# A change to a kernel

A Trainium2 kernel in Tile. Each change is traced through the code before it is run; then its result is given, and at the end why.

## The inputs

From the reference program:

~~~python
D_MODEL = 1024
BATCH = 1
SEQ = 256
DEPTH = 1
GDN_HEADS = 8
GDN_DK = 128
GDN_DV = 128
GDN_CONV = 4
CHUNK = 64
SC_WIDTH = D_MODEL
SC_CONV = 3
D_FF_RAW = (8 * D_MODEL + 2) // 3
D_FF = (D_FF_RAW + 255) // 256 * 256
EPS = 1e-6
N_MOD = 6
QK_W = GDN_HEADS * GDN_DK
V_W = GDN_HEADS * GDN_DV
QKV_W = 2 * QK_W + V_W
Q_OFF = 0
K_OFF = Q_OFF + QK_W
V_OFF = K_OFF + QK_W
Z_OFF = V_OFF + V_W
A_OFF = Z_OFF + V_W
BETA_OFF = A_OFF + GDN_HEADS
SCB_OFF = BETA_OFF + GDN_HEADS
SCC_OFF = SCB_OFF + SC_WIDTH
SCX_OFF = SCC_OFF + SC_WIDTH
GA_OFF = SCX_OFF + SC_WIDTH
GB_OFF = GA_OFF + D_MODEL
IN_COLS = GB_OFF + D_MODEL
N_HEADS = 16
HEAD_DIM = D_MODEL // N_HEADS
D_FF_2 = ((8 * D_MODEL // 3 + 255) // 256) * 256
CONV_WIDTH = 3
N_MIXERS = 2
MOBA_BLOCK = 256
MOBA_TOPK = 3
MOBA_QCHUNK = 32
SB_QBLOCK = 128
REL_BUCKETS = 32
REL_MAX_DIST = 128
NORM_EPS = 1e-6
NEG = -1e30
_drawn_inputs = setup_inputs
def setup_inputs(seed=0):
    out = dict(first_inputs(seed))
    for name, value in second_inputs(seed + 1).items():
        if name != "x":
            out[name + "_2"] = value
    return out
def setup_inputs(seed=0):
    import zlib
    import numpy as np
    out = dict(_drawn_inputs(seed))
    spreads = {}
    factors = {'norm1_w': 6.663,
     'gdn_a_log': 2.777,
     'gdn_norm_w': 8.0,
     'norm2_w': 8.0,
     'normf_w': 2.704,
     'attn_norm_2': 6.297,
     'ffn_norm_2': 4.148,
     'conv_b_2': 4.265,
     'final_norm_2': 2.905}
    for name, (base, spread) in spreads.items():
        noise = np.random.default_rng([zlib.crc32(name.encode()), seed]).standard_normal(out[name].shape)
        drawn = base * np.exp(spread * noise) if base else spread * noise
        out[name] = jnp.asarray(drawn.astype(out[name].dtype))
    for name, factor in factors.items():
        out[name] = (out[name] * factor).astype(out[name].dtype)
    return out
~~~

## The kernel

This version passes the check below. Parts that the changes do not touch are left out, as marked.

~~~python
import math
from collections import deque
from contextlib import ExitStack
import numpy as np
import concourse.bass as bass
import concourse.tile as tile
from concourse import mybir
from concourse._compat import with_exitstack
F32 = mybir.dt.float32
F32R = mybir.dt.float32r
AF = mybir.ActivationFunctionType
OP = mybir.AluOpType
AX = mybir.AxisListType
P = 128
D = 1024
S = 256
KT = D // P
FF = 2816
NF = FF // P
GH = 8
NH = 16
DH = 64
EPS = 1e-6
NEG = -1e30
RAW = 4
SPL = 5
LAG = 4
HOP = 2
DEFER = 8
LEVELS = (2, 4, 8, 16, 32, 64)
C_ID, C_M1, C_LV = 0, 128, 256
C_W0 = C_LV + len(LEVELS) * P
C_W1, C_W2, C_W3, C_TRI, C_NEG = (C_W0 + i * P for i in range(1, 6))
C_ALL = C_NEG + P
def shape_constants():
    t = np.arange(P)
    same = (t[:, None] // 64) == (t[None, :] // 64)
    c = np.zeros((P, C_ALL), np.float32)
    c[:, C_ID:C_ID + P] = np.eye(P)
    first = t < 64
    le = t[:, None] <= t[None, :]
# ... lines 42 to 59 left out
def body(ctx, tc, a, out):
    nc = tc.nc
    V, A, G, PE, SY = nc.vector, nc.scalar, nc.gpsimd, nc.tensor, nc.sync
    cst = ctx.enter_context(tc.tile_pool(name="cst", bufs=1))
    slot = ctx.enter_context(tc.tile_pool(name="slot", bufs=1))
    rawp = ctx.enter_context(tc.tile_pool(name="rawp", bufs=RAW))
    splp = ctx.enter_context(tc.tile_pool(name="splp", bufs=SPL))
    wk = ctx.enter_context(tc.tile_pool(name="wk", bufs=2))
    psm = ctx.enter_context(tc.tile_pool(name="psm", bufs=1, space=bass.MemoryType.PSUM))
    pss = ctx.enter_context(tc.tile_pool(name="pss", bufs=1, space=bass.MemoryType.PSUM))
    drp = ctx.enter_context(tc.tile_pool(name="drp", bufs=1, space=bass.MemoryType.DRAM))
    ctx.enter_context(tc.manual_schedule())
    gens, done, clock = [], set(), [0]
    postq, dq, lows = [], deque(), deque()
    mmfree = deque(range(4))
    def start(g, delay=1):
        gens.append([g, clock[0] + delay])
    def tick_posts():
        fresh = 0
        for p in list(postq):
# ... lines 80 to 89 left out
            except StopIteration:
                postq.remove(p)
    def tick(n=2, posts=True):
        clock[0] += 1
        if posts and dq:
            dq.popleft()()
        if posts:
            tick_posts()
        m = 0
        for g in list(gens):
            if g[1] <= clock[0]:
                try:
                    d = next(g[0])
                except StopIteration:
                    gens.remove(g)
                    continue
                if d is None:
                    d = 2
                if d == 0:
                    g[1] = clock[0] + 1
                    continue
                g[1] = clock[0] + d
                m += 1
                if m >= n:
                    break
    def wait_gens(*keys):
        wait_for(*keys, posts=False)
    def wait_for(*keys, posts=True):
        n = 0
        while not all(k in done for k in keys):
            tick(99, posts)
            n += 1
            assert n < 5000, (keys, done)
    freeb = deque(range(4))
    def bank():
        i = freeb.popleft()
        return i, pss.tile([P, 512], F32, name=f"sd{i}", tag=f"sd{i}", bufs=1)
    def rsqrt(o, i):
        G.tensor_tensor(o, i, nhalf[:, :i.shape[-1]], OP.pow)
    xtok = []
    for t in range(2):
        xt = rawp.tile([P, 2048], F32, name="raw", tag="raw")
        SY.dma_start(xt[:, :D], a["x"][0, t * P:(t + 1) * P, :])
        xtok.append(xt)
    cn = cst.tile([P, C_W0], F32, name="cn")
    A.dma_start(cn, a["const"][:, :C_W0])
    ce = slot.tile([P, C_ALL - C_W0], F32, name="ce", tag="K")
    G.dma_start(ce, a["const"][:, C_W0:])
    ident = cn[:, C_ID:C_ID + P]
    va = slot.tile([P, P], F32, name="va", tag="B")
    vb = slot.tile([P, P], F32, name="vb", tag="C")
    vc = slot.tile([P, P], F32, name="vc", tag="F")
    vd = slot.tile([P, P], F32, name="vd", tag="G")
    for v in (va, vb, vc, vd):
        V.memset(v, 0.0)
    def rows(dst, r0, src, q):
        n = src.shape[0] // P
        q.dma_start(dst[r0:r0 + n, :], src.rearrange("(r c) -> r c", c=P))
    rows(va, 104, a["c"][0], A)
    rows(va, 0, a["b_ada"][0], A)
    rows(va, 48, a["b_ada_f"], G)
    rows(va, 64, a["norm1_w"][0], A)
    rows(va, 72, a["norm2_w"][0], G)
    rows(va, 80, a["normf_w"], G)
    rows(va, 88, a["attn_norm_2"][0], G)
    rows(va, 96, a["ffn_norm_2"][0], G)
    for j in range(4):
        rows(vb, j * 24, a["gdn_conv_w"][0, j], G)
    for j in range(3):
        rows(vb, 96 + j * 8, a["sc_conv_w"][0, j], G)
    for j in range(2):
        rows(vc, j * 44, a["conv_w_2"][0, j], G)
    rows(vd, 0, a["conv_w_2"][0, 2], G)
    rows(vd, 44, a["conv_b_2"][0], G)
    rows(vc, 88, a["gdn_norm_w"][0], G)
    G.dma_start(vd[96:112, 0:32], a["rel_bias_2"])
    hp = cst.tile([P, 2, GH], F32, name="hp")
    for j, n in enumerate(("gdn_a_log", "gdn_dt_bias")):
        src = a[n]
        G.dma_start(hp[:, j, :], bass.AP(tensor=src.tensor, offset=src.offset, ap=[[0, P], [1, GH]]))
    nhalf = cst.tile([P, 32], F32, name="nhalf")
    V.memset(nhalf, -0.5)
    ones = cst.tile([P, 1], F32, name="ones")
    V.memset(ones, 1.0)
    colA = cst.tile([P, P], F32, name="colA")
    colB = cst.tile([P, P], F32, name="colB")
    colC = cst.tile([P, P], F32, name="colC")
    colD = cst.tile([P, P], F32, name="colD")
    cact = cst.tile([P, KT], F32, name="cact")
    mod = cst.tile([P, 8, KT], F32, name="mod")
    a1 = cst.tile([P, KT], F32, name="a1")
    a2 = cst.tile([P, KT], F32, name="a2")
    cf = cst.tile([P, KT], F32, name="cf")
    cfa = cst.tile([P, KT], F32, name="cfa")
    sha = cst.tile([P, KT], F32, name="sha")
    SH1, SC1, G1, SH2, SC2, G2, SHF, SCF = range(8)
    chunks, events, mms = [], [], []
    st = dict(load=0, ev=0, xload=2)
    state = {}
    def load_chunks(upto):
        while st["load"] < min(upto, len(chunks)):
            ch = chunks[st["load"]]
            t = rawp.tile([P, 2048], F32, name="raw", tag="raw")
            n, c = ch["n"], ch["c"]
            v = t[:, :n * c].rearrange("p (k c) -> p k c", c=c)
            SY.dma_start(v, ch["src"])
            ch["v"] = v
            st["load"] += 1
    def chunk(src2d, k0, nk, c0, nc_):
        chunks.append(dict(src=src2d[k0 * P:(k0 + nk) * P, c0:c0 + nc_].rearrange("(k p) c -> p k c", p=P),
                           n=nk, c=nc_))
        return len(chunks) - 1
    units = []
    def unit(ci, off, nk, mov, post, ncols=P, acc=None, width=S, key=None, need=(), pneed=()):
        u = dict(ci=ci, off=off, nk=nk, mov=mov, post=post, ncols=ncols, acc=acc, width=width, key=key,
                 need=need, pneed=pneed, idx=len(units), split=False)
        units.append(u)
        events.append(("w", ci, u))
        return u
    def ada_event(ci, fn):
        events.append(("a", ci, fn))
    def emit_event():
        kind, ci, e = events[st["ev"]]
        load_chunks(ci + 1)
        raw = chunks[ci]["v"]
        st["ev"] += 1
        last = st["ev"] == len(events) or events[st["ev"]][1] != ci
        if kind == "w":
            u = e
            n, w = u["nk"], u["ncols"]
            while lows:
                lows.popleft()()
            hi = splp.tile([P, KT, P], F32R, name="whi", tag="whi")
            lo = splp.tile([P, KT, P], F32R, name="wlo", tag="wlo")
            r = raw[:, :, u["off"]:u["off"] + w]
            A.activation(hi[:, :n, :w], r, AF.Copy)
            u["hi"], u["lo"] = hi, lo
            def low():
                V.tensor_tensor(lo[:, :n, :w], r, hi[:, :n, :w].bitcast(F32), OP.subtract)
                u["split"] = True
                if last:
                    load_chunks(ci + 1 + RAW)
            lows.append(low)
        else:
            while lows:
                lows.popleft()()
            dq.append(lambda: e(raw, 0))
            def second():
                e(raw, 1)
                if last:
                    load_chunks(ci + 1 + RAW)
            dq.append(second)
    def consume(uidx):
        while st["ev"] < len(events):
            kind, ci, e = events[st["ev"]]
            if kind == "w" and e["idx"] > uidx:
                return
            emit_event()
    accs_ = {}
    def acc_tile(v):
        if v in (SC1, SHF):
            accs_["t"] = slot.tile([P, D], F32, name="acc", tag="E")
        return accs_["t"]
    def ada_chunk(v, j):
        src = a["w_ada"][0] if v < 6 else a["w_ada_f"]
        ci = chunk(src, 2 * j, 2, (v if v < 6 else v - 6) * D, D)
        def go(raw, i):
            k = 2 * j + i
            if k == 0:
                if "ada" in state:
                    wait_gens(("mod", state["ada"]))
                state["ada"] = v
                acc = acc_tile(v)
                V.tensor_scalar(acc, raw[:, 0, :], cact[:, 0:1], None, op0=OP.mult)
            else:
                acc = accs_["t"]
                V.scalar_tensor_tensor(acc, raw[:, i, :], cact[:, k:k + 1], acc, op0=OP.mult, op1=OP.add)
            if k == KT - 1:
                start(ada_finish(v), 1 if v in (SC1, SH1) else 6)
        ada_event(ci, go)
# ... lines 270 to 273 left out
        acc = accs_["t"]
# ... lines 275 to 293 left out
    def take(tag):
        i = room[tag].popleft()
        t = wk.tile([P, S], F32, name=f"{tag}{i}", tag=f"{tag}{i}", bufs=1)
        owner[id(t)] = (t, tag, i)
        return t
    def give(t):
        _, tag, i = owner.pop(id(t))
        room[tag].append(i)
    def space(tag, n=1):
        while len(room[tag]) < n:
            yield 0
    def scratch():
        return wk.tile([P, P], F32, name="junk", tag="junk", bufs=1)
    def split_to(hi, lo, src):
        A.activation(hi, src, AF.Copy)
        V.tensor_tensor(lo, src, hi.bitcast(F32), OP.subtract)
    def mov_of(hi, lo, ext=False, k0=0):
        def f(k):
            h = hi[:, k0 + k]
            return (h, h[:, :S], lo[:, k0 + k]) if ext else (h, h, lo[:, k0 + k])
        return f
    presum = cst.tile([P, S], F32, name="presum")
    def rms_rows(dst, key):
# ... lines 317 to 321 left out
        m = wk.tile([P, 2], F32, name="rm", tag="rm")
        V.tensor_scalar(m, b[:, :2], 1.0 / D, EPS, op0=OP.mult, op1=OP.add)
        r = wk.tile([P, 2], F32, name="rr", tag="rr")
# ... lines 325 to 331 left out
    def ext_cols(tile_hi, col):
        A.activation(tile_hi[:, :, S], col, AF.Copy)
        V.tensor_tensor(tile_hi[:, :, S + 1], col, tile_hi[:, :, S].bitcast(F32), OP.subtract)
    xT = slot.tile([P, KT, S], F32, name="xT", tag="A")
    h1h = slot.tile([P, KT, S], F32R, name="h1h", tag="B")
    h1l = slot.tile([P, KT, S], F32R, name="h1l", tag="C")
    w_in = a["w_in"][0]
    h1 = mov_of(h1h, h1l)
    Q0, K0, V0, Z0, AB0, SCB0, SCC0, SCX0, GA0, GB0 = 0, 1024, 2048, 3072, 4096, 4112, 5136, 6160, 7184, 8208
    gD = slot.tile([P, GH, 384], F32, name="gD", tag="D")
    gb = cst.tile([P, 2, GH], F32, name="gbeta")
    gg = cst.tile([P, 2, GH], F32, name="gg")
    bias = cst.tile([P, 6, GH], F32, name="gbias")
    def post_ab(ps, rel):
        t = slot.tile([P, S], F32, name="abT", tag="AK")
        V.memset(t, 0.0)
        A.activation(t[:16], ps[:16, :S], AF.Copy)
        rel()
        start(gdn_gates(t), 2)
        yield
    def gdn_gates(t):
# ... lines 353 to 355 left out
        w = cst.tile([P, 12, 2, GH], F32, name="gw")
# ... lines 357 to 364 left out
        V.tensor_scalar(bm, bt, 0.0, None, op0=OP.min)
        A.activation(e, n, AF.Exp, scale=-1.0)
        A.activation(bn, bn, AF.Exp, scale=-1.0)
        A.activation(bm, bm, AF.Exp)
        A.activation(hp[:, 0], hp[:, 0], AF.Exp)
        V.tensor_scalar(u, e, 1.0, None, op0=OP.add)
        A.activation(l, u, AF.Ln)
        V.tensor_scalar(q, u, 1.0, None, op0=OP.is_equal)
# ... lines 373 to 378 left out
        V.scalar_tensor_tensor(l, x, 0.0, l, op0=OP.max, op1=OP.add)
        V.scalar_tensor_tensor(gg, l, -1.0, hp[:, 0:1, :].to_broadcast([P, 2, GH]), op0=OP.mult, op1=OP.mult)
        V.tensor_scalar(bn, bn, 1.0, None, op0=OP.add)
# ... lines 382 to 387 left out
        W = [ce[:, o - C_W0:o - C_W0 + P] for o in (C_W0, C_W1, C_W2, C_W3)]
# ... lines 389 to 396 left out
        for h in range(GH):
# ... lines 398 to 403 left out
            for o, r, j, m in ((0, 0, 0, 0), (64, 64, 1, 64), (256, 128, 4, 0), (320, 192, 5, 64)):
                V.scalar_tensor_tensor(gD[:, h, o:o + 64], b[:, r:r + 64], bias[:, j, h:h + 1], neg[:, m:m + 64],
                                       op0=OP.add, op1=OP.min)
            for o, j in ((128, 2), (192, 3)):
                A.activation(gD[:, h, o:o + 64], b[:, o:o + 64], AF.Exp, bias=bias[:, j, h:h + 1])
            freeb.append(i)
            dv = gD[:, h].rearrange("p (g c) -> p g c", c=P)[:, 0:3:2, :]
# ... lines 411 to 413 left out
    sch = slot.tile([P, KT, S], F32R, name="sch", tag="F")
    scl = slot.tile([P, KT, S], F32R, name="scl", tag="G")
    ctiles, stiles = {}, {}
    def conv_rest(acc_, src, taps):
        for s_, w in taps:
            V.scalar_tensor_tensor(acc_[:, s_:], src[:, :S - s_], w, acc_[:, s_:], op0=OP.mult, op1=OP.add)
    def post_c(j):
        def f(ps, rel):
            yield from space("ct")
            ctiles[j] = take("ct")
            A.activation(ctiles[j], ps[:, :S], AF.Copy)
            rel()
            yield
        return f
    def post_x(j):
        def f(ps, rel):
            yield from space("gx")
            g_ = take("gx")
            ct = ctiles.pop(j)
            V.tensor_tensor(g_, ps[:, :S], ct, OP.mult)
            give(ct)
            rel()
            yield
            yield from space("cv")
            c_ = take("cv")
            w = [colB[:, 96 + i * 8 + j:97 + i * 8 + j] for i in range(3)]
            A.activation(c_, g_, AF.Copy, scale=w[2])
            yield
            conv_rest(c_, g_, ((1, w[1]), (2, w[0])))
            give(g_)
            stiles[j] = c_
            done.add(("sx", j))
            yield
        return f
    def put_split(hi, lo, src, key):
        A.activation(hi, src, AF.Copy)
        yield
        V.tensor_tensor(lo, src, hi.bitcast(F32), OP.subtract)
        done.add(key)
        yield
    def post_b(j):
        def f(ps, rel):
            while ("sx", j) not in done:
                yield
            c_ = stiles.pop(j)
            V.tensor_tensor(c_, ps[:, :S], c_, OP.mult)
            rel()
            yield
            yield from put_split(sch[:, j], scl[:, j], c_, ("sc", j))
            give(c_)
        return f
    KQ = []
    vsl = []
    zg = {}
    ssk = cst.tile([P, GH, 2], F32, name="ssk")
    rk = cst.tile([P, GH, 2], F32, name="rk")
    wsc = cst.tile([P, GH, 2], F32, name="wsc")
    irk = cst.tile([P, GH, 2], F32, name="irk")
    ssq = cst.tile([P, GH, 2], F32, name="ssq")
    def conv4_silu(ps, rel, dst, blk):
        yield from space("cv")
        c_ = take("cv")
        w = [colB[:, i * 24 + blk:i * 24 + blk + 1] for i in range(4)]
        A.activation(c_, ps[:, :S], AF.Copy, scale=w[3])
        yield
        conv_rest(c_, ps, ((1, w[2]), (2, w[1]), (3, w[0])))
        rel()
        yield
        A.activation(dst, c_, AF.Silu)
        give(c_)
    def post_k(h):
        def f(ps, rel):
            if h % 4 == 0:
                KQ.append(slot.tile([P, 4, 512], F32, name=f"KQ{h // 4}", tag="HI"[h // 4]))
            yield from conv4_silu(ps, rel, KQ[h // 4][:, h % 4, 0:S], 8 + h)
            start(gdn_k(h), 5)
            yield
        return f
    def post_q(h):
        def f(ps, rel):
            yield from conv4_silu(ps, rel, KQ[h // 4][:, h % 4, S:2 * S], h)
            start(gdn_q(h), 4)
            yield
        return f
    def post_v(h):
        def f(ps, rel):
            if h == 0:
                vsl.append(slot.tile([P, 2, GH, P], F32, name="vs", tag="J"))
            yield from space("gx")
            t = take("gx")
            yield from conv4_silu(ps, rel, t, 16 + h)
            start(gdn_v(h, t), 5)
            yield
        return f
    def post_z(j):
        def f(ps, rel):
            if j == 0:
                zg["z"] = slot.tile([P, KT, S], F32, name="zT", tag="K")
            A.activation(zg["z"][:, j], ps[:, :S], AF.Silu)
            rel()
            done.add(("z", j))
            yield
        return f
    def post_gb(j):
        def f(ps, rel):
            if j == 0:
                zg["b"] = slot.tile([P, KT, S], F32, name="gbT", tag="L")
            A.activation(zg["b"][:, j], ps[:, :S], AF.Sigmoid)
            rel()
            yield
        return f
    def pair_products(b, h, off):
        k_ = KQ[h // 4][:, h % 4]
        PE.matmul(b[:, 0:256], k_[:, 0:P], k_[:, off:off + 256], start=True, stop=True)
        PE.matmul(b[:, 256:384], k_[:, P:2 * P], k_[:, off + P:off + 256], start=True, stop=True)
    def decayed(dst, b, h):
        V.scalar_tensor_tensor(dst[:, 0:256], b[:, 0:256], wsc[:, h, 0:1], gD[:, h, 0:256], op0=OP.mult, op1=OP.mult)
        V.scalar_tensor_tensor(dst[:, 256:384], b[:, 256:384], wsc[:, h, 1:2], gD[:, h, 256:384],
                               op0=OP.mult, op1=OP.mult)
    def gdn_k(h):
        while not freeb or "D" not in done:
            yield 0
        if "AK" not in state:
            state["AK"] = slot.tile([P, GH, 384], F32, name="AK", tag="AK")
        AK = state["AK"]
# ... lines 539 to 586 left out
    def inverse(g):
        s_ = g % 2
# ... lines 589 to 591 left out
        AK, U = state["AK"], state["U"]
        T = state["TX"][:, s_].rearrange("p (m c) -> p m c", c=P)
        X = state["TX"][:, 2 + s_].rearrange("p (m c) -> p m c", c=P)
        Ug = U[:, g].rearrange("p (m c) -> p m c", c=P)
        blk = [(2 * g + m // 2, 256 * (m % 2)) for m in range(4)]
        AV = AK[:, 2 * g:2 * g + 2, :].rearrange("p h (k c) -> p h k c", c=P)[:, :, 0:3:2, :]
# ... lines 598 to 602 left out
        def get():
            while not freeb:
                yield 0
# ... lines 606 to 652 left out
    def gdn_out(g):
        AK, U = state["AK"], state["U"]
        hs = (2 * g, 2 * g + 1)
        Ug = U[:, g].rearrange("p (m c) -> p m c", c=P)
        def get():
            while not freeb:
                yield 0
        while any((k, h) not in done for k in "vz" for h in hs):
# ... lines 661 to 690 left out
        while any((k, h) not in done for k in "q" for h in hs):
            yield 0
        sc = wk.tile([P, 3, 4], F32, name="osc", tag="osc", bufs=4)
# ... lines 694 to 715 left out
        ot = wk.tile([P, 4, P], F32, name="ot", tag="ot", bufs=1)
# ... lines 717 to 724 left out
        of = wk.tile([P, 512], F32, name="of", tag="ot", bufs=1)
# ... lines 726 to 733 left out
        if ("O", gi) not in state:
            while any(("q", h) not in done for h in range(4 * gi, 4 * gi + 4)):
                yield 0
            state[("O", gi)] = slot.tile([P, 2, 4, S], F32R, name=f"o{gi}", tag="HI"[gi])
# ... lines 738 to 742 left out
    def begin_inverse():
        state["U"] = slot.tile([P, 4, 512], F32, name="U", tag="F")
        state["TX"] = slot.tile([P, 4, 512], F32, name="TX", tag="G")
    def pair_units(w2d, c0, jp, mk, mov, **kw):
        ci = chunk(w2d, 0, KT, c0 + jp * 256, 256)
        for o in range(2):
            unit(ci, o * P, KT, mov, mk(2 * jp + o), **kw)
    def o_mov(k):
        o_ = state[("O", k // 4)]
        return (o_[:, 0, k % 4], o_[:, 0, k % 4], o_[:, 1, k % 4])
    def post_yb(j):
        def f(ps, rel):
            V.tensor_tensor(zg["b"][:, j], ps[:, :S], zg["b"][:, j], OP.mult)
            rel()
            if j == KT - 1:
                begin_inverse()
                for g in range(4):
                    start(inverse(g))
            yield
        return f
    gaT = {}
    def post_ga(j):
        def f(ps, rel):
            if j == 0:
                wait_gens(("mod", G2))
                gaT[0] = slot.tile([P, 4, S], F32, name="gaT", tag="E")
            A.activation(gaT[0][:, j % 4], ps[:, :S], AF.Sigmoid)
            rel()
            yield
        return f
    mix = {}
    def post_ya(j):
        def f(ps, rel):
            if j == 0:
                mix["h"] = slot.tile([P, KT, S], F32R, name="mixh", tag="J")
                mix["l"] = slot.tile([P, KT, S], F32R, name="mixl", tag="K")
            yield from space("cv")
            t = take("cv")
            V.tensor_tensor(t, ps[:, :S], gaT[0][:, j % 4], OP.mult)
            rel()
            V.tensor_tensor(t, t, zg["b"][:, j], OP.add)
            yield
            yield from put_split(mix["h"][:, j], mix["l"][:, j], t, ("mix", j))
            give(t)
        return f
    def mix_mov(k):
        return (mix["h"][:, k], mix["h"][:, k], mix["l"][:, k])
    W2 = S + 2
    h2 = {}
    def next_alloc(dst, hi_n, lo_n, tags, w):
        dst["h"] = slot.tile([P, KT, w], F32R, name=hi_n, tag=tags[0])
        dst["l"] = slot.tile([P, KT, S], F32R, name=lo_n, tag=tags[1])
    def next_input(dst, ks, scale, key):
        sq = {}
        yield from space("sq", len(ks))
# ... lines 798 to 813 left out
        yield
    def mov_ext(dst):
        return lambda k: (dst["h"][:, k], dst["h"][:, k], dst["l"][:, k])
    rows2 = cst.tile([P, S], F32, name="rows2")
    def post_wo(j):
        def f(ps, rel):
            V.scalar_tensor_tensor(xT[:, j], ps[:, :S], mod[:, G1, j:j + 1], xT[:, j], op0=OP.mult, op1=OP.add)
            rel()
            if j == 0:
                next_alloc(h2, "h2h", "h2l", "HI", W2)
                ext_cols(h2["h"], mod[:, SH2])
            yield
            yield from next_input(h2, (j,), a2, "h2")
            if j == KT - 1:
                start(rms_rows(rows2, "rms2"), 3)
        return f
    act = {}
    def alloc_act(tags):
        act["h"] = [slot.tile([P, n, S], F32R, name=f"ah{i}", tag=tags[2 * i]) for i, n in enumerate((8, 8, 6))]
        act["l"] = [slot.tile([P, n, S], F32R, name=f"al{i}", tag=tags[2 * i + 1]) for i, n in enumerate((8, 8, 6))]
    def act_mov(k0):
        return lambda k: (act["h"][k0 // 8][:, k], act["h"][k0 // 8][:, k], act["l"][k0 // 8][:, k])
    def put_act(j, t, key):
        yield from put_split(act["h"][j // 8][:, j % 8], act["l"][j // 8][:, j % 8], t, (key, j))
    sg = {}
    def shift_col(ps):
        c_ = wk.tile([P, 1], F32, name="shc", tag="shc", bufs=6)
        V.tensor_reduce(c_, ps[:, S:S + 2], axis=AX.X, op=OP.add)
        return c_
    def post_gate(j):
        def f(ps, rel):
            if j == 0:
                alloc_act(("F", "G", "B", "C", "J", "K"))
            yield from space("ct")
            t = take("ct")
            V.tensor_tensor(t, ps[:, :S], rows2, OP.mult)
            c_ = shift_col(ps)
            rel()
            yield
            A.activation(t, t, AF.Silu, bias=c_)
            sg[j] = t
            yield
        return f
    def post_up(j):
        def f(ps, rel):
            while j not in sg:
                yield
            yield from space("cv")
            t = take("cv")
            V.tensor_tensor(t, ps[:, :S], rows2, OP.mult)
            c_ = shift_col(ps)
            rel()
            sj = sg.pop(j)
            V.scalar_tensor_tensor(t, t, c_, sj, op0=OP.add, op1=OP.mult)
            give(sj)
            yield
            yield from put_act(j, t, "act")
            give(t)
        return f
    class Acc:
        def __init__(self):
            self.t, self.fresh = None, True
    def long_proj(w2d, mk, key):
        for g in range(2):
            accs = [Acc(), Acc()]
            for k0, nk in ((0, 8), (8, 8), (16, 6)):
                for pr in range(2):
                    j = g * 4 + pr * 2
                    ci = chunk(w2d, k0, nk, j * P, 256)
                    for o in range(2):
                        post = None
                        if k0 == 16 and o == 1:
                            post = mk(j)
                        unit(ci, o * P, nk, act_mov(k0), post, acc=(accs[pr], o * S),
                             key=lambda k, k0=k0: (key, k0 + k))
    xa = {}
    rowf = rows2
    rowa = cst.tile([P, S], F32, name="rowa")
    def post_ffn_out(j0):
        def f(ps, rel):
            if j0 == 0:
                next_alloc(xa, "xah", "xal", "HI", W2)
                ext_cols(xa["h"], sha)
            for o in range(2):
                j = j0 + o
                V.scalar_tensor_tensor(xT[:, j], ps[:, o * S:(o + 1) * S], mod[:, G2, j:j + 1], xT[:, j],
                                       op0=OP.mult, op1=OP.add)
            rel()
            yield
            yield from next_input(xa, (j0, j0 + 1), cfa, "xa")
            if j0 == KT - 2:
                start(rms_rows(rowf, "rmsf"), 3)
                start(second_input())
# ... lines 907 to 932 left out
    def rel_table():
# ... lines 934 to 944 left out
        r = wk.tile([16, 384], F32, name="relr", tag="ot", bufs=1)
# ... lines 946 to 948 left out
        sc = drp.tile([16, P, 384], F32, name="relscr")
        G.dma_start(sc, r[:, None, :].to_broadcast([16, P, 384]))
        for n, tg in enumerate("DL"):
            t = slot.tile([P, NH // 2, S], F32, name=f"relb{n}", tag=tg)
# ... lines 953 to 958 left out
    def post_qkv(kind, j):
        def f(ps, rel):
            if j == 0:
                qkv[kind] = slot.tile([P, KT, S], F32, name="qkv" + kind, tag="JKC"["qkv".index(kind)])
            t = qkv[kind][:, j]
            V.scalar_tensor_tensor(t, ps[:, :S], DH ** -0.5 if kind == "q" else 1.0, rowf, op0=OP.mult, op1=OP.mult)
            c_ = wk.tile([P, 1], F32, name="qc" + kind, tag="qc" + kind, bufs=4)
            V.tensor_reduce(c_, ps[:, S:S + 2], axis=AX.X, op=OP.add)
            rel()
            if kind == "q":
                V.tensor_scalar(c_, c_, DH ** -0.5, None, op0=OP.mult)
            qkv[kind, j] = (t, c_)
            if kind == "v":
                start(attention(j), 2)
            yield
        return f
    def attention(j):
        def get(n=1):
            while len(freeb) < n:
                yield 0
        while "rmsa" not in done or (j >= 2 and ("at", j - 2) not in done):
            yield 0
        if j == 0:
            oat["h"] = slot.tile([P, KT, S], F32R, name="oath", tag="F")
            oat["l"] = slot.tile([P, KT, S], F32R, name="oatl", tag="G")
            oat["s"] = slot.tile([P, 8, S], F32, name="oats", tag="B")
# ... lines 985 to 1002 left out
        for e in range(2):
# ... lines 1004 to 1011 left out
            mx = wk.tile([P, 6], F32, name="mx", tag="mx", bufs=4)
# ... lines 1013 to 1057 left out
    def post_wo2(j):
        def f(ps, rel):
            if j == 0:
                next_alloc(y2, "y2h", "y2l", "BC", S)
            V.tensor_tensor(xT[:, j], ps[:, :S], xT[:, j], OP.add)
            rel()
            yield
            yield from next_input(y2, (j,), colA[:, 96:104], "y2")
            if j == KT - 1:
                start(rms_rows(rows2, "rms3"), 3)
                start(normed())
        return f
    def normed():
        while "rms3" not in done:
            yield 0
        yn["h"] = slot.tile([P, KT, S], F32R, name="ynh", tag="J")
        yn["l"] = slot.tile([P, KT, S], F32R, name="ynl", tag="K")
# ... lines 1075 to 1089 left out
        def f(ps, rel):
            if j == 0 and gate:
                alloc_act(("F", "G", "H", "I", "L", "AK"))
            src = ps
            if deferred:
                yield from space("gx")
                src = take("gx")
                V.tensor_tensor(src, ps[:, :S], rows2, OP.mult)
                rel()
                yield
            yield from space("ct" if gate else "cv")
            c_ = take("ct" if gate else "cv")
            A.activation(c_, src[:, :S], AF.Identity, scale=w2, bias=bc)
            yield
            conv_rest(c_, src, ((1, w1), (2, w0)))
            if deferred:
                give(src)
            else:
                rel()
            if gate:
                yield
                A.activation(c_, c_, AF.Silu)
                sg[j] = c_
                done.add(("sg", j))
                yield
            else:
                while ("sg", j) not in done:
                    yield
                sj = sg.pop(j)
                V.tensor_tensor(c_, c_, sj, OP.mult)
                give(sj)
                yield
                yield from put_act(j, c_, "act2")
                give(c_)
        return f
    fin = {}
    ssp = cst.tile([P, 2, KT], F32, name="ssp")
    def post_down(j0):
        def f(ps, rel):
            if j0 == 0:
                fin["w"] = slot.tile([P, D], F32, name="fnw", tag="B")
                src = a["final_norm_2"]
                G.dma_start(fin["w"], bass.AP(tensor=src.tensor, offset=src.offset, ap=[[0, P], [1, D]]))
                fin["o"] = slot.tile([P, 2, D], F32, name="fout", tag="C")
            V.tensor_tensor(xT[:, j0:j0 + 2].rearrange("p k t -> p (k t)"), ps,
                            xT[:, j0:j0 + 2].rearrange("p k t -> p (k t)"), OP.add)
            rel()
            start(to_tokens(j0), 2)
            yield
        return f
    def to_tokens(j0):
# ... lines 1141 to 1146 left out
        for t in range(2):
            yield from space("gx")
            jk = take("gx")
            A.activation(jk, b[:, t * S:(t + 1) * S], AF.Square, accum_out=ssp[:, t, j0 // 2:j0 // 2 + 1])
            give(jk)
        c0 = j0 * P
        for t in range(2):
            V.tensor_tensor(fin["o"][:, t, c0:c0 + 256], b[:, t * S:(t + 1) * S], fin["w"][:, c0:c0 + 256], OP.mult)
        freeb.append(i)
        done.add(("tok", j0))
    for v in (SC1, SH1):
        for j in range(4):
            ada_chunk(v, j)
    start_ev = len(events)
    ci = chunk(w_in, 0, KT, AB0, 16)
    unit(ci, 0, KT, h1, post_ab, ncols=16)
    later = deque((v, j) for v in (G1, SH2, SC2, G2) for j in range(4))
    def sprinkle():
        if later:
            ada_chunk(*later.popleft())
    def kk(name):
        return lambda k: (name, k)
    for jp in range(4):
        pair_units(w_in, SCC0, jp, post_c, h1)
        pair_units(w_in, SCX0, jp, post_x, h1)
        sprinkle()
        pair_units(w_in, SCB0, jp, post_b, h1)
    for jp in range(4):
        pair_units(w_in, GB0, jp, post_gb, h1)
        sprinkle()
    sc_mov = mov_of(sch, scl)
    for jp in range(4):
        pair_units(w_in, K0, jp, post_k, h1)
        pair_units(a["w_sc_out"][0], 0, jp, post_yb, sc_mov, key=kk("sc"))
        sprinkle()
    for jp in range(4):
        pair_units(w_in, V0, jp, post_v, h1)
        pair_units(w_in, Z0, jp, post_z, h1)
        sprinkle()
    for jp in range(4):
        pair_units(w_in, Q0, jp, post_q, h1)
    for jp in range(2):
        pair_units(w_in, GA0, jp, post_ga, h1)
    for jp in range(4):
# ... lines 1191 to 1193 left out
    for jp in range(4):
# ... lines 1195 to 1197 left out
    for jp in range(NF // 2):
        pair_units(w_fi, 0, jp, post_gate, mov_ext(h2), width=W2, key=kk("h2"), pneed=("rms2",))
        pair_units(w_fi, FF, jp, post_up, mov_ext(h2), width=W2, key=kk("h2"), pneed=("rms2",))
# ... lines 1201 to 1203 left out
    for jp in range(4):
# ... lines 1205 to 1207 left out
    for jp in range(4):
# ... lines 1209 to 1211 left out
    for jp in range(NF // 2):
        for gate in (True, False):
            dfr = nun < DEFER
            pair_units(w_up, 0 if gate else FF, jp, lambda j, gate=gate, dfr=dfr: post_up2(j, gate, dfr),
                       mov_ext(y2 if dfr else yn), key=kk("y2" if dfr else "yn"), pneed=("rms3",))
            nun += 2
    long_proj(a["w_down_2"][0], post_down, "act2")
    load_chunks(RAW - 2)
    freeb_all = deque(freeb)
    i, b = bank()
    for j, v in enumerate((va, vb, vc, vd)):
        PE.transpose(b[:, j * P:(j + 1) * P], v, ident)
    for j, c_ in enumerate((colA, colB, colC, colD)):
        V.tensor_copy(c_, b[:, j * P:(j + 1) * P])
    freeb.append(i)
    A.activation(cact, colA[:, 104:112], AF.Silu)
    state["relT"] = colD[0:32, 96:112]
    ss = wk.tile([P, 2], F32, name="rm", tag="rm")
    rs = wk.tile([P, 2], F32, name="rr", tag="rr")
    scr = slot.tile([P, D], F32, name="scr", tag="L")
    xh = slot.tile([P, 2, D], F32, name="xh", tag="I")
    xhT = slot.tile([P, KT, S], F32, name="xhT", tag="J")
    for t in range(2):
        A.activation(scr, xtok[t][:, :D], AF.Square, accum_out=ss[:, t:t + 1])
    V.tensor_scalar(ss, ss, 1.0 / D, EPS, op0=OP.mult, op1=OP.add)
    rsqrt(rs, ss)
    for t in range(2):
        A.activation(xh[:, t], xtok[t][:, :D], AF.Copy, scale=rs[:, t:t + 1])
    for src, dst in ((None, xT), (xh, xhT)):
        for kp in range(4):
            i, b = bank()
            for o in range(2):
                for t in range(2):
                    k = 2 * kp + o
                    s_ = xtok[t][:, k * P:(k + 1) * P] if src is None else xh[:, t, k * P:(k + 1) * P]
                    PE.transpose(b[:, (2 * o + t) * P:(2 * o + t + 1) * P], s_, ident)
            A.activation(dst[:, 2 * kp:2 * kp + 2].rearrange("p k t -> p (k t)"), b, AF.Copy)
            freeb.append(i)
    while st["ev"] < start_ev:
        emit_event()
    wait_for(("mod", SC1), ("mod", SH1))
    for k in range(KT):
        t = take("gx")
        V.tensor_scalar(t, xhT[:, k], a1[:, k:k + 1], mod[:, SH1, k:k + 1], op0=OP.mult, op1=OP.add)
        split_to(h1h[:, k], h1l[:, k], t)
        give(t)
    for u in units:
        consume(u["idx"] + LAG)
        n = 0
        while not u["split"]:
            lows.popleft()()
        while not mmfree and (not u["acc"] or u["acc"][0].t is None):
            tick(99)
            n += 1
            assert n < 5000
# ... lines 1267 to 1270 left out
        if ac is None or ac.t is None:
            bi = mmfree.popleft()
            ps = psm.tile([P, 512], F32, name=f"mm{bi}", tag=f"mm{bi}")
# ... lines 1274 to 1291 left out
        if u["post"]:
            def rel(bi=bi):
                mmfree.append(bi)
            postq.append(dict(on=False, t=0, need=u["pneed"], gen=u["post"](ps, rel)))
# ... lines 1296 to 1299 left out
    m = wk.tile([P, 2], F32, name="rm", tag="rm")
    V.tensor_reduce(m, ssp[:, :, :KT // 2], axis=AX.X, op=OP.add)
    V.tensor_scalar(m, m, 1.0 / D, EPS, op0=OP.mult, op1=OP.add)
    r = wk.tile([P, 2], F32, name="rr", tag="rr")
# ... lines 1304 to 1309 left out
_INS = ['x', 'c', 'w_ada', 'b_ada', 'norm1_w', 'w_in', 'gdn_conv_w', 'gdn_a_log', 'gdn_dt_bias', 'gdn_norm_w',
# ... lines 1311 to 1313 left out
def kernel(**inputs):
# ... lines 1315 to 1320 left out
    const, onehot = shape_constants()
    arrays["in_const_dram"], arrays["in_onehot_dram"] = const, onehot
    aps = {n[3:-5]: nc.dram_tensor(n, v.shape, _mybir.dt.from_np(v.dtype), kind="ExternalInput").ap()
           for n, v in arrays.items()}
    out = nc.dram_tensor("out_0_dram", (1, S, D), F32, kind="ExternalOutput").ap()
# ... lines 1326 to 1330 left out
~~~

## The check

Each version is built for the chip and then run in the instruction-level simulator with its race detector on. The run must end, and the outputs must be finite and agree with the reference within bounds. A version can fail by a data race, a semaphore race, a deadlock, NaN or inf, wrong values, a read of memory that it has not written, or a refusal by the build. The simulator fills memory that was never written with NaN and refuses most reads of bytes that still belong to an earlier tile. Tile gives a tile its slot at its first write; tiles of one tag take their slots in the order in which the code first writes them, while other ready work may be reordered; a deadlock over slots is found when the kernel is built.

## Change 1, to the kernel above

~~~diff
--- before.py
+++ after.py
@@ -27,6 +27,7 @@
 LAG = 4
 HOP = 2
 DEFER = 8
+NB = 6
 LEVELS = (2, 4, 8, 16, 32, 64)
 C_ID, C_M1, C_LV = 0, 128, 256
 C_W0 = C_LV + len(LEVELS) * P
@@ -126,43 +127,43 @@
         return i, pss.tile([P, 512], F32, name=f"sd{i}", tag=f"sd{i}", bufs=1)
     def rsqrt(o, i):
         G.tensor_tensor(o, i, nhalf[:, :i.shape[-1]], OP.pow)
-    xtok = []
-    for t in range(2):
-        xt = rawp.tile([P, 2048], F32, name="raw", tag="raw")
-        SY.dma_start(xt[:, :D], a["x"][0, t * P:(t + 1) * P, :])
-        xtok.append(xt)
-    cn = cst.tile([P, C_W0], F32, name="cn")
-    A.dma_start(cn, a["const"][:, :C_W0])
-    ce = slot.tile([P, C_ALL - C_W0], F32, name="ce", tag="K")
-    G.dma_start(ce, a["const"][:, C_W0:])
-    ident = cn[:, C_ID:C_ID + P]
     va = slot.tile([P, P], F32, name="va", tag="B")
+    va2 = slot.tile([P, P], F32, name="va2", tag="J")
     vb = slot.tile([P, P], F32, name="vb", tag="C")
     vc = slot.tile([P, P], F32, name="vc", tag="F")
     vd = slot.tile([P, P], F32, name="vd", tag="G")
-    for v in (va, vb, vc, vd):
+    for v in (va, va2, vb, vc, vd):
         V.memset(v, 0.0)
     def rows(dst, r0, src, q):
         n = src.shape[0] // P
         q.dma_start(dst[r0:r0 + n, :], src.rearrange("(r c) -> r c", c=P))
-    rows(va, 104, a["c"][0], A)
-    rows(va, 0, a["b_ada"][0], A)
-    rows(va, 48, a["b_ada_f"], G)
-    rows(va, 64, a["norm1_w"][0], A)
-    rows(va, 72, a["norm2_w"][0], G)
-    rows(va, 80, a["normf_w"], G)
-    rows(va, 88, a["attn_norm_2"][0], G)
-    rows(va, 96, a["ffn_norm_2"][0], G)
+    xtok = slot.tile([P, 2, D], F32, name="xtok", tag="H")
+    cn = cst.tile([P, C_W0], F32, name="cn")
+    ident = cn[:, C_ID:C_ID + P]
+    rows(va, 104, a["c"][0], SY)
+    A.dma_start(ident, a["const"][:, :P])
+    for t in range(2):
+        A.dma_start(xtok[:, t], a["x"][0, t * P:(t + 1) * P, :])
+    rows(va, 0, a["b_ada"][0], SY)
+    rows(va, 64, a["norm1_w"][0], SY)
+    for j in range(3):
+        rows(vb, 96 + j * 8, a["sc_conv_w"][0, j], G)
     for j in range(4):
         rows(vb, j * 24, a["gdn_conv_w"][0, j], G)
-    for j in range(3):
-        rows(vb, 96 + j * 8, a["sc_conv_w"][0, j], G)
+    rows(va2, 48, a["b_ada_f"], G)
+    rows(va2, 72, a["norm2_w"][0], G)
+    rows(va2, 80, a["normf_w"], G)
+    rows(va2, 88, a["attn_norm_2"][0], G)
+    rows(va2, 96, a["ffn_norm_2"][0], G)
     for j in range(2):
         rows(vc, j * 44, a["conv_w_2"][0, j], G)
     rows(vd, 0, a["conv_w_2"][0, 2], G)
     rows(vd, 44, a["conv_b_2"][0], G)
     rows(vc, 88, a["gdn_norm_w"][0], G)
     G.dma_start(vd[96:112, 0:32], a["rel_bias_2"])
+    ce = slot.tile([P, C_ALL - C_W0], F32, name="ce", tag="K")
+    G.dma_start(ce, a["const"][:, C_W0:])
+    G.dma_start(cn[:, P:], a["const"][:, P:C_W0])
     hp = cst.tile([P, 2, GH], F32, name="hp")
     for j, n in enumerate(("gdn_a_log", "gdn_dt_bias")):
         src = a[n]
@@ -192,7 +193,12 @@
             t = rawp.tile([P, 2048], F32, name="raw", tag="raw")
             n, c = ch["n"], ch["c"]
             v = t[:, :n * c].rearrange("p (k c) -> p k c", c=c)
-            SY.dma_start(v, ch["src"])
+            if isinstance(ch["src"], list):
+                w = n // len(ch["src"])
+                for q, src in enumerate(ch["src"]):
+                    SY.dma_start(v[:, q * w:(q + 1) * w], src)
+            else:
+                SY.dma_start(v, ch["src"])
             ch["v"] = v
             st["load"] += 1
     def chunk(src2d, k0, nk, c0, nc_):
@@ -411,9 +417,7 @@
             A.activation(dv, dv, AF.Exp)
             yield
         done.add("D")
-    sch = slot.tile([P, KT, S], F32R, name="sch", tag="F")
-    scl = slot.tile([P, KT, S], F32R, name="scl", tag="G")
-    ctiles, stiles = {}, {}
+    ctiles, sct = {}, {}
     def conv_rest(acc_, src, taps):
         for s_, w in taps:
             V.scalar_tensor_tensor(acc_[:, s_:], src[:, :S - s_], w, acc_[:, s_:], op0=OP.mult, op1=OP.add)
@@ -425,26 +429,30 @@
             rel()
             yield
         return f
+    def sc_conv(j, ct, ps, rel):
+        yield from space("gx")
+        g_ = take("gx")
+        V.tensor_tensor(g_, ps, ct, OP.mult)
+        give(ct)
+        rel()
+        yield
+        w = [colB[:, 96 + i * 8 + j:97 + i * 8 + j] for i in range(3)]
+        A.activation(sct["t"][:, j], g_, AF.Copy, scale=w[2])
+        yield
+        conv_rest(sct["t"][:, j], g_, ((1, w[1]), (2, w[0])))
+        give(g_)
+        done.add(("sx", j))
+        yield
     def post_x(j):
         def f(ps, rel):
-            yield from space("gx")
-            g_ = take("gx")
-            ct = ctiles.pop(j)
-            V.tensor_tensor(g_, ps[:, :S], ct, OP.mult)
-            give(ct)
-            rel()
-            yield
-            yield from space("cv")
-            c_ = take("cv")
-            w = [colB[:, 96 + i * 8 + j:97 + i * 8 + j] for i in range(3)]
-            A.activation(c_, g_, AF.Copy, scale=w[2])
-            yield
-            conv_rest(c_, g_, ((1, w[1]), (2, w[0])))
-            give(g_)
-            stiles[j] = c_
-            done.add(("sx", j))
-            yield
-        return f
+            yield from sc_conv(j, ctiles.pop(j), ps[:, :S], rel)
+        return f
+    def post_cx(j, ps, rel):
+        yield from space("ct")
+        ct = take("ct")
+        A.activation(ct, ps[:, :S], AF.Copy)
+        yield
+        yield from sc_conv(j, ct, ps[:, S:2 * S], rel)
     def put_split(hi, lo, src, key):
         A.activation(hi, src, AF.Copy)
         yield
@@ -455,12 +463,11 @@
         def f(ps, rel):
             while ("sx", j) not in done:
                 yield
-            c_ = stiles.pop(j)
+            c_ = sct["t"][:, j]
             V.tensor_tensor(c_, ps[:, :S], c_, OP.mult)
             rel()
             yield
-            yield from put_split(sch[:, j], scl[:, j], c_, ("sc", j))
-            give(c_)
+            yield from put_split(sct["h"][:, j], sct["l"][:, j], c_, ("sc", j))
         return f
     KQ = []
     vsl = []
@@ -1154,10 +1161,12 @@
             V.tensor_tensor(fin["o"][:, t, c0:c0 + 256], b[:, t * S:(t + 1) * S], fin["w"][:, c0:c0 + 256], OP.mult)
         freeb.append(i)
         done.add(("tok", j0))
-    for v in (SC1, SH1):
-        for j in range(4):
-            ada_chunk(v, j)
-    start_ev = len(events)
+    w_ada = a["w_ada"][0]
+    for kt in range(KT):
+        chunks.append(dict(src=[w_ada[:, v * D + kt * P:v * D + (kt + 1) * P].rearrange("(r p) c -> p r c", p=P)
+                                for v in (SH1, SC1)], n=2 * KT, c=P))
+        chunks.append(dict(src=[w_in[kt * P:(kt + 1) * P, c0:c0 + NB * P].rearrange("(k p) c -> p k c", p=P)
+                                for c0 in (SCC0, SCX0)], n=2, c=NB * P))
     ci = chunk(w_in, 0, KT, AB0, 16)
     unit(ci, 0, KT, h1, post_ab, ncols=16)
     later = deque((v, j) for v in (G1, SH2, SC2, G2) for j in range(4))
@@ -1166,15 +1175,17 @@
             ada_chunk(*later.popleft())
     def kk(name):
         return lambda k: (name, k)
-    for jp in range(4):
+    for jp in range(NB // 2, 4):
         pair_units(w_in, SCC0, jp, post_c, h1)
         pair_units(w_in, SCX0, jp, post_x, h1)
+    for jp in range(4):
         sprinkle()
         pair_units(w_in, SCB0, jp, post_b, h1)
     for jp in range(4):
         pair_units(w_in, GB0, jp, post_gb, h1)
         sprinkle()
-    sc_mov = mov_of(sch, scl)
+    def sc_mov(k):
+        return (sct["h"][:, k], sct["h"][:, k], sct["l"][:, k])
     for jp in range(4):
         pair_units(w_in, K0, jp, post_k, h1)
         pair_units(a["w_sc_out"][0], 0, jp, post_yb, sc_mov, key=kk("sc"))
@@ -1216,45 +1227,112 @@
                        mov_ext(y2 if dfr else yn), key=kk("y2" if dfr else "yn"), pneed=("rms3",))
             nun += 2
     long_proj(a["w_down_2"][0], post_down, "act2")
-    load_chunks(RAW - 2)
-    freeb_all = deque(freeb)
+    load_chunks(RAW)
     i, b = bank()
-    for j, v in enumerate((va, vb, vc, vd)):
-        PE.transpose(b[:, j * P:(j + 1) * P], v, ident)
-    for j, c_ in enumerate((colA, colB, colC, colD)):
-        V.tensor_copy(c_, b[:, j * P:(j + 1) * P])
+    PE.transpose(b[:, :P], va, ident)
+    V.tensor_copy(colA[:, 104:112], b[:, 104:112])
+    V.tensor_copy(colA[:, 0:48], b[:, 0:48])
+    V.tensor_copy(colA[:, 64:72], b[:, 64:72])
     freeb.append(i)
     A.activation(cact, colA[:, 104:112], AF.Silu)
-    state["relT"] = colD[0:32, 96:112]
     ss = wk.tile([P, 2], F32, name="rm", tag="rm")
     rs = wk.tile([P, 2], F32, name="rr", tag="rr")
     scr = slot.tile([P, D], F32, name="scr", tag="L")
-    xh = slot.tile([P, 2, D], F32, name="xh", tag="I")
-    xhT = slot.tile([P, KT, S], F32, name="xhT", tag="J")
     for t in range(2):
-        A.activation(scr, xtok[t][:, :D], AF.Square, accum_out=ss[:, t:t + 1])
+        A.activation(scr, xtok[:, t], AF.Square, accum_out=ss[:, t:t + 1])
     V.tensor_scalar(ss, ss, 1.0 / D, EPS, op0=OP.mult, op1=OP.add)
     rsqrt(rs, ss)
+    for kp in range(4):
+        i, b = bank()
+        for o in range(2):
+            for t in range(2):
+                k = 2 * kp + o
+                PE.transpose(b[:, (2 * o + t) * P:(2 * o + t + 1) * P], xtok[:, t, k * P:(k + 1) * P], ident)
+        A.activation(xT[:, 2 * kp:2 * kp + 2].rearrange("p k t -> p (k t)"), b, AF.Copy)
+        freeb.append(i)
+    i, b = bank()
     for t in range(2):
-        A.activation(xh[:, t], xtok[t][:, :D], AF.Copy, scale=rs[:, t:t + 1])
-    for src, dst in ((None, xT), (xh, xhT)):
-        for kp in range(4):
+        PE.transpose(b[:, t * P:(t + 1) * P], rs[:, t:t + 1].to_broadcast([P, P]), ident)
+    A.activation(rows2, b[:, :S], AF.Copy)
+    freeb.append(i)
+    accs_["t"] = slot.tile([P, D], F32, name="acc", tag="E")
+    ac4 = accs_["t"].rearrange("p (b v c) -> p b v c", v=2, c=P)
+    pacc = []
+    for j in range(NB):
+        if j < 4:
+            bi = mmfree.popleft()
+            pacc.append((psm.tile([P, 512], F32, name=f"mm{bi}", tag=f"mm{bi}"), mmfree, bi))
+        else:
             i, b = bank()
-            for o in range(2):
-                for t in range(2):
-                    k = 2 * kp + o
-                    s_ = xtok[t][:, k * P:(k + 1) * P] if src is None else xh[:, t, k * P:(k + 1) * P]
-                    PE.transpose(b[:, (2 * o + t) * P:(2 * o + t + 1) * P], s_, ident)
-            A.activation(dst[:, 2 * kp:2 * kp + 2].rearrange("p k t -> p (k t)"), b, AF.Copy)
+            pacc.append((b, freeb, i))
+    sct["t"] = slot.tile([P, KT, S], F32, name="sct", tag="L")
+    wsp = {}
+    def su_mm(kt, js):
+        (ch, cl), (xh_, xl) = wsp[kt]
+        for j in js:
+            ps = pacc[j][0]
+            for o, (wh, wl) in enumerate(((ch, cl), (xh_, xl))):
+                hi, lo = (w.rearrange("p a b -> p (a b)")[:, j * P:(j + 1) * P] for w in (wh, wl))
+                p_ = ps[:, o * S:(o + 1) * S]
+                for n, (w, m) in enumerate(((hi, h1h), (hi, h1l), (lo, h1h))):
+                    PE.matmul(p_, w, m[:, kt], start=(kt == 0 and o == 0 and n == 0),
+                              stop=(kt == KT - 1 and n == 2), skip_group_check=True)
+            if kt == KT - 1:
+                postq.append(dict(on=False, t=0, need=(),
+                                  gen=post_cx(j, ps, lambda j=j: pacc[j][1].append(pacc[j][2]))))
+                tick()
+    for kt in range(KT):
+        load_chunks(2 * kt + 2)
+        ra, rw = chunks[2 * kt]["v"], chunks[2 * kt + 1]["v"]
+        rv = ra.rearrange("p (v r) c -> p v r c", v=2)
+        ak = ac4[:, kt % 2]
+        V.tensor_scalar(ak, rv[:, :, 0, :], cact[:, 0:1], None, op0=OP.mult)
+        for r in range(1, KT):
+            V.scalar_tensor_tensor(ak, rv[:, :, r, :], cact[:, r:r + 1], ak, op0=OP.mult, op1=OP.add)
+        load_chunks(2 * kt + 1 + RAW)
+        wsp[kt] = []
+        for o in range(2):
+            wh = splp.tile([P, KT, P], F32R, name="whi", tag="whi")
+            wl = splp.tile([P, KT, P], F32R, name="wlo", tag="wlo")
+            A.activation(wh.rearrange("p a b -> p (a b)")[:, :NB * P], rw[:, o], AF.Copy)
+            wsp[kt].append((wh, wl))
+        if kt:
+            su_mm(kt - 1, range(NB - 2))
+        i, b = bank()
+        for v in range(2):
+            PE.matmul(b[:, v:v + 1], ak[:, v], ones, start=True, stop=True)
+        V.tensor_tensor(mod[:, 0:2, kt], b[:, 0:2], colA[:, kt:16:8], OP.add)
+        freeb.append(i)
+        V.scalar_tensor_tensor(a1[:, kt:kt + 1], mod[:, SC1, kt:kt + 1], 1.0, colA[:, 64 + kt:65 + kt],
+                               op0=OP.add, op1=OP.mult)
+        t = take("gx")
+        V.scalar_tensor_tensor(t, xT[:, kt], a1[:, kt:kt + 1], rows2, op0=OP.mult, op1=OP.mult)
+        shc = mod[:, SH1, kt:kt + 1]
+        A.activation(h1h[:, kt], t, AF.Identity, bias=shc)
+        for o in range(2):
+            wh, wl = (w.rearrange("p a b -> p (a b)")[:, :NB * P] for w in wsp[kt][o])
+            V.tensor_tensor(wl, rw[:, o], wh.bitcast(F32), OP.subtract)
+            if o == 0:
+                V.scalar_tensor_tensor(h1l[:, kt], t, shc, h1h[:, kt].bitcast(F32), op0=OP.add, op1=OP.subtract)
+        give(t)
+        load_chunks(2 * kt + 2 + RAW)
+        if kt:
+            su_mm(kt - 1, range(NB - 2, NB))
+        if kt == 4:
+            i, b = bank()
+            for j, v in enumerate((va2, vb, vc, vd)):
+                PE.transpose(b[:, j * P:(j + 1) * P], v, ident)
+            V.tensor_copy(colA[:, 48:64], b[:, 48:64])
+            V.tensor_copy(colA[:, 72:104], b[:, 72:104])
+            for j, c_ in enumerate((colB, colC, colD)):
+                V.tensor_copy(c_, b[:, (j + 1) * P:(j + 2) * P])
             freeb.append(i)
-    while st["ev"] < start_ev:
-        emit_event()
-    wait_for(("mod", SC1), ("mod", SH1))
-    for k in range(KT):
-        t = take("gx")
-        V.tensor_scalar(t, xhT[:, k], a1[:, k:k + 1], mod[:, SH1, k:k + 1], op0=OP.mult, op1=OP.add)
-        split_to(h1h[:, k], h1l[:, k], t)
-        give(t)
+    state["relT"] = colD[0:32, 96:112]
+    sct["h"] = slot.tile([P, KT, S], F32R, name="sch", tag="F")
+    sct["l"] = slot.tile([P, KT, S], F32R, name="scl", tag="G")
+    for u in units[:3]:
+        consume(u["idx"])
+    su_mm(KT - 1, range(NB))
     for u in units:
         consume(u["idx"] + LAG)
         n = 0
~~~

### Trace

1. The hunks in order.
 - Constants: adds `NB = 6`.
 - Prologue: `xtok` leaves `rawp` for `slot` tag "H"; `va2` is added in tag "J"; `vb`, `vc`, `vd` stay in "C", "F", "G". DMA queues and order change, and `cn` loads in two parts.
 - `load_chunks`: accepts a list of sources.
 - Short convolution: `sch`/`scl` become `sct["h"]`/`sct["l"]`; `sct["t"]` replaces the `cv` results; `sc_conv` and `post_cx` are new.
 - Event list: the SC1/SH1 `ada_chunk` events become 16 direct chunks, two per `kt`.
 - Unit list: C and X units remain only for jp = 3; `sc_mov` is a function.
 - Start-up: transposes of `va` only at first, a new `kt` loop building `mod`, `a1`, `h1h`, `h1l`, `su_mm` into six banks, and the transposes of `va2, vb, vc, vd` at `kt == 4`.

2. List sources. For an ada chunk n = 16, two sources, w = 8, so the DMAs fill `v[:, 0:8]` (SH1) and `v[:, 8:16]` (SC1), 16·128 = 2048 columns. For a weight chunk n = 2, w = 1, c = 768, so 1536 columns fit. `rv[:, :, r, :]` is [P, 2, 128], equal to `ak = ac4[:, kt % 2]`. Shapes agree.

3. Raw ring of 4. `load_chunks(RAW)` loads chunks 0..3. At kt = 0, `load_chunks(2 * kt + 1 + RAW)` loads chunk 4 into chunk 0's slot after all reads of `ra` are written; `load_chunks(2 * kt + 2 + RAW)` loads chunk 5 after the two subtractions that read `rw`. At kt = 7, it reaches chunks 18 and 19. The first event has ci = 16, matching the AB0 chunk. The ring closes.

4. Does `splp` (SPL = 5) run out? Each kt takes two `whi` and two `wlo`. At kt = 1, four are live; `su_mm(0, ...)` is written in full within kt = 1. At kt = 2 the sixth tile needs the first of kt = 0, whose readers are already written on PE. At the end, two of kt = 7 plus three from `units[:3]` make five. This holds only as long as `su_mm(0)` can run, which needs `h1h` and `h1l`.

5. PSUM. `pacc` takes mm0..mm3 and two of four `sd` banks; two remain rotating. In `su_mm` only `kt == 0 and o == 0 and n == 0` sets start. The Trainium skill's PSUM page says the start flag clears the whole 2 KiB bank's bits and that a matmul without it overwrites where the bit is clear. So columns 256:512 overwrite at their first matmul and accumulate after. One bank is 512 fp32, exactly two halves. Correct values. The `b[:, v:v+1]` pair are single complete groups in disjoint columns.

6. `mod[:, 0:2, kt]` takes `colA[:, kt:16:8]`, columns kt and kt + 8, the rows of `b_ada` for SH1 = 0 and SC1 = 1. These columns were copied by `V.tensor_copy(colA[:, 0:48], ...)`; norm1 by `64:72`; `c` by `104:112`. All are written before the loop. `rows2` holds the transposed, broadcast `rs` and is written before use; `ones` is memset above.

7. Slots of the start-up tiles. `xtok` in "H" and `va2` in "J" have their last readers before the tags' later tiles `KQ0` and `vs`. `scr` in "L" ends before `sct["t"]` is first written at kt = 7. `va` in "B" is read only by `PE.transpose(b[:, :P], va, ident)`, before the first write of `h1h`, tag "B". That one closes.

8. Does the same hold for `vb`? Its line stays `vb = slot.tile([P, P], F32, name="vb", tag="C")`, and the unchanged line for the low half is `h1l = slot.tile([P, KT, S], F32R, name="h1l", tag="C")`. The pool is `tile_pool(name="slot", bufs=1)`, so tag "C" has one slot. `vb` is first written by `V.memset(v, 0.0)`. `h1l` is first written at kt = 0 by `V.scalar_tensor_tensor(h1l[:, kt], t, shc, ...)`. The last reader of `vb` is `PE.transpose(b[:, j * P:(j + 1) * P], v, ident)` under `if kt == 4`. In the old code that transpose preceded the first write of `h1l`; now it follows it by four trips.

9. Following the dependency. The release of `vb` depends on all its accessors, including the kt = 4 transpose. The kt = 0 write of `h1l` therefore waits for that transpose. On PE, the transpose comes after `su_mm(0, range(NB - 2))` at kt = 1, which issues `PE.matmul(p_, w, m[:, kt], ...)` with m = `h1l`, so it waits for the `h1l` write. On V, the blocked write also stands before the kt = 1 `V.tensor_scalar(ak, ...)` and every later V instruction. The cycle is `h1l` write → release of `vb` → transpose at kt = 4 → `su_mm(0)` ahead of it on PE → `h1l` write.

10. Could reordering free it? The transposes' own operands are ready early, so a scheduler free to hoist them could break the PE edge. Their destination is a `bank()` tile first written after the earlier `sd` tiles of the same tag, which belong to the kt < 4 `mod` matmuls. Those need `ak` from V at kt = 1..3, all behind the blocked `h1l` write in V's order. Moreover the body enters `tc.manual_schedule()`, which points to keeping the written order. A way out would need V, PE, ACT and the DMA loads all to run trips ahead, past the `h1l` write and past `splp`'s fifth tile, which waits on `su_mm(0)`. That is not a plausible order.

11. `vc` in "F" and `vd` in "G": their last read is also at kt = 4, but `sct["h"]` and `sct["l"]` are created after the loop and written in `post_b`. No cycle there. `colB`, read by `sc_conv`, is written at kt = 4, and `post_cx` is queued only at kt = 7, so the weights arrive in time on paper.

12. `sct["t"]` in "L" against `gbT` in "L": the last `post_b` reads it two steps after starting, near `post_gb(0)`. The exact spacing depends on `tick_posts`, which is partly left out, so no finding is taken from it.

13. Weighing. The arithmetic, PSUM flags and rings trace clean. The certain fault in written order is tag "C": `h1l` needs the slot at kt = 0 while `vb` is still to be read at kt = 4, behind matmuls that need `h1l`. It is met first, when slots are assigned during the build, before any value exists. The forecast is a deadlock over the slot.

Verdict before the run: it deadlocks (chance of passing: 6 in 100).

### Result

The version deadlocked.

~~~text
DeadlockException: Deadlock detected!
Tile raw_242 (needed by I-243, InstDMACopy from kernel.py::199) is waiting for a slot of tag 'raw' (without tag= or offset=, a tile's tag is its name) of pool 'rawp' (bufs=4); all of that tag's slots are held by raw_156, raw_159, raw_162, raw_222.
Tile h1l_140 (needed by I-240, InstTensorScalarPtr from kernel.py::1316) is waiting for a slot of tag 'C' of pool 'slot' (bufs=1); all of that tag's slots are held by vb_82.
If the tiles on a line above must be live at the same time, raise bufs= for their tag or give some of them another tag.
  line 1404, in kernel: with _tile.TileContext(nc) as tc:
~~~

## Why change 1 failed

Another version passed the same check. Against the failing version:

~~~diff
--- before.py
+++ after.py
@@ -127,9 +127,9 @@
         return i, pss.tile([P, 512], F32, name=f"sd{i}", tag=f"sd{i}", bufs=1)
     def rsqrt(o, i):
         G.tensor_tensor(o, i, nhalf[:, :i.shape[-1]], OP.pow)
-    va = slot.tile([P, P], F32, name="va", tag="B")
+    va = slot.tile([P, P], F32, name="va", tag="I")
     va2 = slot.tile([P, P], F32, name="va2", tag="J")
-    vb = slot.tile([P, P], F32, name="vb", tag="C")
+    vb = slot.tile([P, P], F32, name="vb", tag="AK")
     vc = slot.tile([P, P], F32, name="vc", tag="F")
     vd = slot.tile([P, P], F32, name="vd", tag="G")
     for v in (va, va2, vb, vc, vd):
@@ -1265,7 +1265,6 @@
         else:
             i, b = bank()
             pacc.append((b, freeb, i))
-    sct["t"] = slot.tile([P, KT, S], F32, name="sct", tag="L")
     wsp = {}
     def su_mm(kt, js):
         (ch, cl), (xh_, xl) = wsp[kt]
@@ -1328,6 +1327,7 @@
                 V.tensor_copy(c_, b[:, (j + 1) * P:(j + 2) * P])
             freeb.append(i)
     state["relT"] = colD[0:32, 96:112]
+    sct["t"] = slot.tile([P, KT, S], F32, name="sct", tag="J")
     sct["h"] = slot.tile([P, KT, S], F32R, name="sch", tag="F")
     sct["l"] = slot.tile([P, KT, S], F32R, name="scl", tag="G")
     for u in units[:3]:
~~~

Tag "C" of `tile_pool(name="slot", bufs=1)` has one slot, and the message names its holder and its waiter: `vb_82` and `h1l_140`. The change moved `PE.transpose(b[:, j * P:(j + 1) * P], v, ident)` over `(va2, vb, vc, vd)` under `if kt == 4`. At kt = 0, `V.scalar_tensor_tensor(h1l[:, kt], ...)` (I-240) already needs the slot.

`vb` is released only after its transpose. On PE that transpose stands behind `su_mm(0, range(NB - 2))`, whose matmuls read `h1l[:, 0]`. The release thus waits on the write that waits for it.

The raw line follows likely from the same block. Four slots hold what the count gives as chunks 1 to 4. `raw_242` would be chunk 5, which needs chunk 1's slot, and chunk 1's last reader is the `o == 1` subtraction, written after I-240 on the same engine.

The deciding rule comes from the check's text and the message: a tile takes its slot at first write, and a tag with `bufs=1` holds one live tile.

In the starting kernel both tiles also used "C", but all four transposes preceded the first `h1l` write. The repair's `vb ... tag="AK"` takes `vb` out of "C" and so cures the cycle; the remaining edits are not needed for it.

On a chip. The build stops while the instructions are being ordered, so no program exists and nothing reaches a chip.

The trace in hindsight. The forecast was right, by the right cause: steps 8 and 9 decided it, and the message prints the same pair.

Step 10 is false in "`splp`'s fifth tile, which waits on `su_mm(0)`". With SPL = 5 per tag and two `whi` per trip, the fifth gets a free slot; the sixth, at kt = 2, waits, as step 4 counted.

Step 7's "first written at kt = 7" and step 11's "queued only at kt = 7" hold only for the argument of `su_mm`, not for a trip of the loop: `su_mm(KT - 1, range(NB))` is called after the loop, so `post_cx` is queued and `sct["t"]` is first written after it.

Step 10's reading of `manual_schedule` was a guess; the result settles that no reordering freed the slot. Step 12 rested on the left-out `tick_posts` and stays open (not run); the passing version puts `sct["t"]` in "J", so it lacks that overlap.

To carry over. When a change moves a tile's last read later, check every tile sharing its tag with `bufs=1`: if the successor's first write now comes earlier, and the moved read is kept behind work that needs that write by an order that Tile may not change (as the written order under `tc.manual_schedule()` here), the build deadlocks.
